# Reordering the second slot of each page step in the decode-attention pipeline across the tensor, scalar and vector engines

A Trainium2 kernel in raw Bass, reviewed for correctness before it was run.

## The reference

~~~python
import jax, jax.numpy as jnp
from jax import lax
import numpy as np
D_MODEL = 1024
BATCH = 1
SEQ = 512
DEPTH = 1
DEC_BATCH = 8
DEC_SEQ = 4
PAST_LEN = 4096
PAGE_SIZE = 128
D_PLE = 256
D_MIX = D_MODEL
H_A = 8
NOPE = 64
ROPE = 32
V_DIM = 64
Q_LORA = 384
KV_LORA = 256
ROPE_BASE = 10000.0
Q_BLOCK = 128
SCALE = (NOPE + ROPE) ** -0.5
H_B = 8
N_B = 64
DECAY_LORA = 64
ICLR_LORA = 64
LNX_EPS = 64e-5
W_A = H_A * V_DIM
W_B = H_B * N_B
EPS = 1e-6
NEG = -1e30
C_Q = 0
C_KV = C_Q + Q_LORA
C_KPE = C_KV + KV_LORA
C_GA = C_KPE + ROPE
C_GB = C_GA + W_A
C_SHIFT = C_GB + W_B
C_TOTAL = C_SHIFT + 3 * W_B + DECAY_LORA + ICLR_LORA
N_SHIFT = C_TOTAL - C_SHIFT
kernel_name = "hymba_mla_rwkv7_step"
def _rmsnorm(x, g):
    xf = x.astype(jnp.float32)
    y = xf * lax.rsqrt(jnp.mean(xf * xf, axis=-1, keepdims=True) + EPS)
    return (y * g).astype(x.dtype)
def _rope_tables(pos):
    inv = ROPE_BASE ** (-jnp.arange(0, ROPE, 2, dtype=jnp.float32) / ROPE)
    ang = pos.astype(jnp.float32)[:, None] * inv[None, :]
    return jnp.cos(ang), jnp.sin(ang)
def _apply_rope(x, cos, sin):
    x1, x2 = x[..., :ROPE // 2], x[..., ROPE // 2:]
    return jnp.concatenate([x1 * cos - x2 * sin, x2 * cos + x1 * sin], axis=-1).astype(x.dtype)
def _front(x, prev_proj, pos, norm_in, w_in, mu_shift, q_a_norm, w_uq, kv_a_norm, g_qn, g_qp, g_kp):
    xn = _rmsnorm(x, norm_in)
    p_all = jnp.einsum('btd,dc->btc', xn, w_in)
    cur = p_all[..., C_SHIFT:]
    prev = jnp.concatenate([prev_proj[:, None, :].astype(cur.dtype), cur[:, :-1]], axis=1)
    shifted = cur + (prev - cur) * mu_shift
    cos, sin = _rope_tables(pos)
    c_q = _rmsnorm(p_all[..., C_Q:C_KV], q_a_norm)
    c_kv = _rmsnorm(p_all[..., C_KV:C_KPE], kv_a_norm)
    q = jnp.einsum('btc,chd->bthd', c_q, w_uq)
    q_nope = _rmsnorm(q[..., :NOPE], g_qn)
    q_pe = _apply_rope(_rmsnorm(q[..., NOPE:], g_qp), cos[None, :, None], sin[None, :, None])
    k_pe = _apply_rope(_rmsnorm(p_all[..., C_KPE:C_GA], g_kp), cos[None], sin[None])
    gate_a = p_all[..., C_GA:C_GB]
    gate_b = p_all[..., C_GB:C_SHIFT]
    return xn, q_nope, q_pe, c_kv, k_pe, gate_a, gate_b, shifted
def _decompress(c_kv, w_ukv, g_kn):
    kv = jnp.einsum('btc,chd->bthd', c_kv, w_ukv)
    return _rmsnorm(kv[..., :NOPE], g_kn), kv[..., NOPE:]
def _attn_partial(qn, qp, kn, kp, v, mask):
    s = (jnp.einsum('bqhd,bkhd->bhqk', qn, kn) + jnp.einsum('bqhr,bkr->bhqk', qp, kp)).astype(jnp.float32) * SCALE
    if mask is not None:
        s = jnp.where(mask, s, NEG)
    m = jnp.max(s, axis=-1)
    e = jnp.exp(s - m[..., None])
    return m, jnp.sum(e, axis=-1), jnp.einsum('bhqk,bkhd->bhqd', e, v.astype(jnp.float32))
def _merge(p1, p2):
    m1, l1, a1 = p1
    m2, l2, a2 = p2
    m = jnp.maximum(m1, m2)
    s1, s2 = jnp.exp(m1 - m), jnp.exp(m2 - m)
    return m, l1 * s1 + l2 * s2, a1 * s1[..., None] + a2 * s2[..., None]
def _prompt_attention(qn, qp, kn, kp, v):
    B, T = qn.shape[0], qn.shape[1]
    kpos = jnp.arange(T)
    def block(i):
        start = i * Q_BLOCK
        qn_b = lax.dynamic_slice_in_dim(qn, start, Q_BLOCK, axis=1)
        qp_b = lax.dynamic_slice_in_dim(qp, start, Q_BLOCK, axis=1)
        qpos = start + jnp.arange(Q_BLOCK)
        mask = (kpos[None, :] <= qpos[:, None])[None, None]
        _, l, acc = _attn_partial(qn_b, qp_b, kn, kp, v, mask)
        return acc / l[..., None]
    o = lax.map(block, jnp.arange(T // Q_BLOCK))
    return jnp.transpose(o, (1, 0, 3, 2, 4)).reshape(B, T, W_A).astype(qn.dtype)
def _sample_attention(qn, qp, kn_new, kp_new, v_new, cache_ckv, cache_kpe, layer, page_table, w_ukv, g_kn):
    Bd, Tq = qn.shape[0], qn.shape[1]
    init = (jnp.full((Bd, H_A, Tq), NEG, jnp.float32), jnp.zeros((Bd, H_A, Tq), jnp.float32),
            jnp.zeros((Bd, H_A, Tq, V_DIM), jnp.float32))
    def step(carry, phys):
        c_blk = cache_ckv[layer, phys]
        kp_blk = cache_kpe[layer, phys]
        kn_blk, v_blk = _decompress(c_blk, w_ukv, g_kn)
        return _merge(carry, _attn_partial(qn, qp, kn_blk, kp_blk, v_blk, None)), None
    carry, _ = lax.scan(step, init, page_table.T)
    causal = (jnp.arange(Tq)[None, :] <= jnp.arange(Tq)[:, None])[None, None]
    _, l, acc = _merge(carry, _attn_partial(qn, qp, kn_new, kp_new, v_new, causal))
    o = acc / l[..., None]
    return jnp.transpose(o, (0, 2, 1, 3)).reshape(Bd, Tq, W_A).astype(qn.dtype)
def _wkv7_scan(r, w, k, v, kk, a, S0):
    xs = tuple(jnp.swapaxes(t.astype(jnp.float32), 0, 1) for t in (r, w, k, v, kk, a))
    def step(S, inp):
        r_t, w_t, k_t, v_t, kk_t, a_t = inp
        sa = jnp.einsum('bhvk,bhk->bhv', S, kk_t)
        S = S * w_t[:, :, None, :] - sa[..., None] * (kk_t * a_t)[:, :, None, :] + v_t[..., None] * k_t[:, :, None, :]
        return S, jnp.einsum('bhvk,bhk->bhv', S, r_t)
    S, y = lax.scan(step, S0.astype(jnp.float32), xs)
    return jnp.swapaxes(y, 0, 1), S
def _rwkv(shifted, gate_b, S0, w_decay0, w_decay_up, a0, w_iclr_up, k_k, k_a, r_k, lnx_w, lnx_b):
    B, T = shifted.shape[0], shifted.shape[1]
    hs = lambda t: t.reshape(B, T, H_B, N_B)
    r = shifted[..., 0:W_B]
    k = shifted[..., W_B:2 * W_B]
    v = shifted[..., 2 * W_B:3 * W_B]
    xw = shifted[..., 3 * W_B:3 * W_B + DECAY_LORA]
    xa = shifted[..., 3 * W_B + DECAY_LORA:]
    w_log = -jax.nn.softplus(-(w_decay0 + jnp.tanh(xw) @ w_decay_up).astype(jnp.float32)) - 0.5
    decay = jnp.exp(-jnp.exp(w_log))
    a = jax.nn.sigmoid((a0 + xa @ w_iclr_up).astype(jnp.float32))
    kk = hs(k * k_k).astype(jnp.float32)
    kk = kk / jnp.maximum(jnp.sqrt(jnp.sum(kk * kk, axis=-1, keepdims=True)), 1e-12)
    k_mod = hs(k.astype(jnp.float32) * (1.0 + (a - 1.0) * k_a))
    r_h, v_h = hs(r).astype(jnp.float32), hs(v).astype(jnp.float32)
    y, S = _wkv7_scan(r_h, hs(decay), k_mod, v_h, kk, hs(a), S0)
    mean = jnp.mean(y, axis=-1, keepdims=True)
    var = jnp.mean(jnp.square(y - mean), axis=-1, keepdims=True)
    y = ((y - mean) * lax.rsqrt(var + LNX_EPS)).reshape(B, T, W_B) * lnx_w + lnx_b
    bonus = jnp.sum(r_h * k_mod * r_k, axis=-1, keepdims=True) * v_h
    y = (y + bonus.reshape(B, T, W_B)) * jax.nn.silu(gate_b.astype(jnp.float32))
    return y.astype(shifted.dtype), S
def _back(x, o_a, gate_a, o_b, w_out, p_l, w_ple, ple_norm, w_ple_gate):
    mixed = jnp.concatenate([o_a * jax.nn.silu(gate_a), o_b], axis=-1)
    x1 = x + jnp.einsum('btc,cd->btd', mixed, w_out)
    g = jax.nn.sigmoid(jnp.einsum('btd,de->bte', _rmsnorm(x1, ple_norm), w_ple_gate))
    return x1 + jnp.einsum('btp,pd->btd', p_l, w_ple) * g
def setup_inputs(seed: int = 0) -> dict:
    key = jax.random.key(seed)
    ks = iter(jax.random.split(key, 48))
    f32 = jnp.float32
    nrm = lambda shape, scale: jax.random.normal(next(ks), shape, f32) * scale
    gain = lambda shape: 1.0 + nrm(shape, 0.05)
    n_pages = PAST_LEN // PAGE_SIZE
    n_used = DEC_BATCH * n_pages
    n_pool = n_used + max(n_used // 4, 1)
    perm = jax.random.permutation(next(ks), n_pool)
    page_table = perm[:n_used].reshape(DEC_BATCH, n_pages).astype(jnp.int32)
    return {
        "x_prompt": nrm((BATCH, SEQ, D_MODEL), 1.0),
        "x_sample": nrm((DEC_BATCH, DEC_SEQ, D_MODEL), 1.0),
        "p_prompt": nrm((DEPTH, BATCH, SEQ, D_PLE), 1.0),
        "p_sample": nrm((DEPTH, DEC_BATCH, DEC_SEQ, D_PLE), 1.0),
        "cache_ckv": nrm((DEPTH, n_pool, PAGE_SIZE, KV_LORA), 1.0),
        "cache_kpe": nrm((DEPTH, n_pool, PAGE_SIZE, ROPE), 1.0),
        "state_wkv": nrm((DEPTH, DEC_BATCH, H_B, N_B, N_B), 0.3),
        "state_shift": nrm((DEPTH, DEC_BATCH, D_MODEL), 1.0),
        "page_table": page_table,
        "norm_in": gain((DEPTH, D_MODEL)),
        "w_in": nrm((DEPTH, D_MODEL, C_TOTAL), D_MODEL ** -0.5),
        "mu_shift": jax.random.uniform(next(ks), (DEPTH, N_SHIFT), f32, 0.0, 1.0),
        "q_a_norm": gain((DEPTH, Q_LORA)),
        "w_uq": nrm((DEPTH, Q_LORA, H_A, NOPE + ROPE), Q_LORA ** -0.5),
        "kv_a_norm": gain((DEPTH, KV_LORA)),
        "w_ukv": nrm((DEPTH, KV_LORA, H_A, NOPE + V_DIM), KV_LORA ** -0.5),
        "g_q_nope": gain((DEPTH, NOPE)),
        "g_q_pe": gain((DEPTH, ROPE)),
        "g_k_nope": gain((DEPTH, NOPE)),
        "g_k_pe": gain((DEPTH, ROPE)),
        "w_decay0": jax.random.uniform(next(ks), (DEPTH, W_B), f32, -6.0, -1.0),
        "w_decay_up": nrm((DEPTH, DECAY_LORA, W_B), 0.1 * DECAY_LORA ** -0.5),
        "a0": nrm((DEPTH, W_B), 0.1),
        "w_iclr_up": nrm((DEPTH, ICLR_LORA, W_B), 0.5 * ICLR_LORA ** -0.5),
        "k_k": 0.85 + nrm((DEPTH, W_B), 0.05),
        "k_a": gain((DEPTH, W_B)),
        "r_k": nrm((DEPTH, H_B, N_B), 0.1),
        "lnx_w": gain((DEPTH, W_B)),
        "lnx_b": nrm((DEPTH, W_B), 0.01),
        "w_out": nrm((DEPTH, D_MIX, D_MODEL), D_MIX ** -0.5),
        "w_ple": nrm((DEPTH, D_PLE, D_MODEL), D_PLE ** -0.5),
        "ple_norm": gain((DEPTH, D_MODEL)),
        "w_ple_gate": nrm((DEPTH, D_MODEL, D_MODEL), D_MODEL ** -0.5),
    }
def reference(x_prompt, x_sample, p_prompt, p_sample, cache_ckv, cache_kpe, state_wkv, state_shift, page_table,
              norm_in, w_in, mu_shift, q_a_norm, w_uq, kv_a_norm, w_ukv, g_q_nope, g_q_pe, g_k_nope, g_k_pe,
              w_decay0, w_decay_up, a0, w_iclr_up, k_k, k_a, r_k, lnx_w, lnx_b, w_out, w_ple, ple_norm, w_ple_gate):
    B, T = x_prompt.shape[0], x_prompt.shape[1]
    Bd, Tq = x_sample.shape[0], x_sample.shape[1]
    pos_p = jnp.arange(T)
    pos_s = PAST_LEN + jnp.arange(Tq)
    y_p, y_s = x_prompt, x_sample
    ckv_pl, ckv_sl, kpe_pl, kpe_sl, wkv_pl, wkv_sl, sh_pl, sh_sl = [], [], [], [], [], [], [], []
    for i in range(DEPTH):
        front_w = (norm_in[i], w_in[i], mu_shift[i], q_a_norm[i], w_uq[i], kv_a_norm[i], g_q_nope[i], g_q_pe[i], g_k_pe[i])
        rwkv_w = (w_decay0[i], w_decay_up[i], a0[i], w_iclr_up[i], k_k[i], k_a[i], r_k[i], lnx_w[i], lnx_b[i])
        xn, qn, qp, ckv, kpe, ga, gb, sh = _front(y_p, jnp.zeros((B, N_SHIFT), y_p.dtype), pos_p, *front_w)
        kn, v = _decompress(ckv, w_ukv[i], g_k_nope[i])
        o_a = _prompt_attention(qn, qp, kn, kpe, v)
        o_b, S_p = _rwkv(sh, gb, jnp.zeros((B, H_B, N_B, N_B), jnp.float32), *rwkv_w)
        y_p = _back(y_p, o_a, ga, o_b, w_out[i], p_prompt[i], w_ple[i], ple_norm[i], w_ple_gate[i])
        ckv_pl.append(ckv); kpe_pl.append(kpe); wkv_pl.append(S_p); sh_pl.append(xn[:, -1])
        prev_proj = jnp.einsum('bd,dc->bc', state_shift[i], w_in[i][:, C_SHIFT:])
        xn_s, qn_s, qp_s, ckv_s, kpe_s, ga_s, gb_s, sh_s = _front(y_s, prev_proj, pos_s, *front_w)
        kn_s, v_s = _decompress(ckv_s, w_ukv[i], g_k_nope[i])
        o_a_s = _sample_attention(qn_s, qp_s, kn_s, kpe_s, v_s, cache_ckv, cache_kpe, i, page_table, w_ukv[i], g_k_nope[i])
        o_b_s, S_s = _rwkv(sh_s, gb_s, state_wkv[i], *rwkv_w)
        y_s = _back(y_s, o_a_s, ga_s, o_b_s, w_out[i], p_sample[i], w_ple[i], ple_norm[i], w_ple_gate[i])
        ckv_sl.append(ckv_s); kpe_sl.append(kpe_s); wkv_sl.append(S_s); sh_sl.append(xn_s[:, -1])
    ckv_prompt, ckv_sample = jnp.stack(ckv_pl), jnp.stack(ckv_sl)
    kpe_prompt, kpe_sample = jnp.stack(kpe_pl), jnp.stack(kpe_sl)
    wkv_prompt, wkv_sample = jnp.stack(wkv_pl), jnp.stack(wkv_sl)
    shift_prompt, shift_sample = jnp.stack(sh_pl), jnp.stack(sh_sl)
    return (y_p, y_s, ckv_prompt, ckv_sample, kpe_prompt, kpe_sample, wkv_prompt, wkv_sample, shift_prompt, shift_sample)
_drawn_inputs = setup_inputs
def setup_inputs(seed=0):
    import zlib
    import numpy as np
    out = dict(_drawn_inputs(seed))
    spreads = {}
    factors = {'cache_ckv': 6.372,
     'cache_kpe': 8.0,
     'q_a_norm': 8.0,
     'g_q_nope': 8.0,
     'g_q_pe': 8.0,
     'g_k_nope': 8.0,
     'w_decay_up': 8.0,
     'lnx_w': 3.437,
     'lnx_b': 23.926,
     'ple_norm': 22.5}
    for name, (base, spread) in spreads.items():
        noise = np.random.default_rng([zlib.crc32(name.encode()), seed]).standard_normal(out[name].shape)
        drawn = base * np.exp(spread * noise) if base else spread * noise
        out[name] = __import__('jax').numpy.asarray(drawn.astype(out[name].dtype))
    for name, factor in factors.items():
        out[name] = (out[name] * factor).astype(out[name].dtype)
    return out
~~~

## The kernel before

This version passed the check below.

Parts that the change does not touch are left out, as marked.

~~~python
import math
from contextlib import ExitStack
import concourse.bass as bass
from concourse import mybir
import numpy as np
F32 = mybir.dt.float32
I32 = mybir.dt.int32
U32 = mybir.dt.uint32
ALU = mybir.AluOpType
ACT = mybir.ActivationFunctionType
AX = mybir.AxisListType
P = 128
D = 1024
KD = D // P
TP, BS, TS = 512, 8, 4
NS = BS * TS
NT = TP // P + 1
TALL = TP + NS
TEXT = TALL + BS
PLE = 256
H, NOPE, ROPE, VD = 8, 64, 32, 64
HD = NOPE + ROPE
QL, KVL = 384, 256
PAST, PAGE = 4096, 128
EPS = 1e-6
SCALE = HD ** -0.5
LNX_EPS = 64e-5
NEG = -1e30
HN = 64
LN_EXP = "natural_log_exp_and_others"
PAIRS = H // 2
C_KV = QL
C_KPE = C_KV + KVL
C_GA = C_KPE + ROPE
C_GB = C_GA + H * VD
NAT = C_GB + H * HN
NRW = 3 * H * HN + 128
RWC = NRW // P
ROWS = {}
# ... lines 40 to 44 left out
NROWS = _at
COLS = {}
# ... lines 47 to 50 left out
NCOLS = _at
CONST = {}
# ... lines 53 to 92 left out
CONSTS = shape_constants()
NCONST = CONST["newmask"][0]
GT = 4
NPG = PAST // PAGE
STEPS = NPG // GT
NSTEP = BS * STEPS
GATHERED = 5 * STEPS
RING = 4
R_RING = 3
QH = H * TS
NORM, TURN, MISC = (0, 1), 2, 3
CHUNK_SLOTS = (NT - 1) * 17
SEQ_SLOTS = 24
LAT_SLOTS = 3 + 7 * (NT - 1) + 4
ATTN_SLOTS = 2 + H * (NT - 1)
PREP_SLOTS = 5
TAIL_SLOTS = NSTEP * GT + 1 - CHUNK_SLOTS - SEQ_SLOTS - LAT_SLOTS - ATTN_SLOTS - PREP_SLOTS
# ... lines 110 to 138 left out
def build(nc, io):
    top = ExitStack()
    with top:
        def kept_sems(*names):
            return [top.enter_context(nc.semaphore(n)) for n in names]
        stage_sems = []
        def sems(*names):
            stage_sems.extend(nc.alloc_semaphore(n) for n in names)
# ... lines 147 to 151 left out
        PS = top.enter_context(nc.psum_tensor("PS", [P, 8, 512], F32))
# ... lines 153 to 173 left out
        BT = place("BT", [P, PAIRS, TALL])
        kT = place("kT", [P, PAIRS, TALL])
        AR = place("AR", [P, PAIRS, 2, TALL])
# ... lines 177 to 221 left out
        V, A, G = dve_step.link, act_step.link, pool_step.link
# ... lines 223 to 237 left out
        HR = ROPE // 2
# ... lines 239 to 296 left out
        first_in, norm_in, aux_in, w_lat, table_in, pages_in = kept_sems("first_in", "norm_in", "aux_in", "w_lat", "table_in", "pages_in")
        x_in = kept_sems(*(f"x_in_{i}" for i in range(NT + 1)))
        w_in = sems("w_in_a", "w_in_b")
        x_stat, xn_ready, xT_ps, xT_act, xT_dve = sems(
            "x_stat", "xn_ready", "xT_ps", "xT_act", "xT_dve")
        (nat_ps, nat_act, nat_dve, group_ps, group_sb, sum_ps, sum_sb, rw_ps, cur_act, cur_dve, diff_ready, rw_done) = sems(
            "nat_ps", "nat_act", "nat_dve", "group_ps", "group_sb", "sum_ps", "sum_sb", "rw_ps", "cur_act", "cur_dve",
            "diff_ready", "rw_done")
        (l_rms, c_norm, ct_ps, ct_act, ct_dve, qkv_ps, q_sb, kv_sb, q_sq, k_sq, h_sum, h_rms, q_n, pe_n, kr_done, kh_done,
         qt_ps, qt_act, qt_dve, h_ref, qg_sb, wk_ps, wk_sb, qgt_ps, qgt_sb, qp_ps, qp_sb, qr_ps, qr_sb, sn_ps, sn_sb, snt_ps,
         pn_sh, pn_sb, pnt_ps, pnt_sb, av_ps, av_sb, wk_cut, tanh_done, z_ps, z_sb) = sems(*(
            "l_rms c_norm ct_ps ct_act ct_dve qkv_ps q_sb kv_sb q_sq k_sq h_sum h_rms q_n pe_n kr_done kh_done "
            "qt_ps qt_act qt_dve h_ref qg_sb wk_ps wk_sb qgt_ps qgt_sb qp_ps qp_sb qr_ps qr_sb sn_ps sn_sb snt_ps "
            "pn_sh pn_sb pnt_ps pnt_sb av_ps av_sb wk_cut tanh_done z_ps z_sb").split())
        SI = NT - 1
        s_rows = nat[0:NS, SI, :]
        shifts_out = 16 * (1 + BS)
        parts = ((0, TALL // 2), (TALL // 2, TALL))
        def big(b):
            return PS[:, b, 0:TALL // 2], PS[:, b + 1, 0:TALL // 2]
        ext_rows = tile_rows + [BS]
        HALF = TEXT // 2
        NM = NT - 1
        NU = 4 * NM
        NFIRST = CONST["lnscale"][0] + 1
        (slot_taken, k_ps, k_sb, tn_sb, rp_ps, no_ps, no_sb, red_sb,
         ri_sb, scale_sb, scale_ps, np_sb, top_sb, al_sb, eq_sb, ew_ps, ew_sb, vv_ps, acc_sb, dve_a) = kept_sems(*(
            "slot_taken k_ps k_sb tn_sb rp_ps no_ps no_sb red_sb "
            "ri_sb scale_sb scale_ps np_sb top_sb al_sb eq_sb ew_ps ew_sb vv_ps acc_sb dve_a").split())
        c_in = [kept_sems(*(f"c_in{half}{x}" for x in range(RING))) for half in "ab"]
        block_in = kept_sems("block_in_a", "block_in_b")
        late_in = kept_sems("late_in_a", "late_in_b")
        lo_sb, hi_sb = kept_sems("lo_sb", "hi_sb")
        r_in = kept_sems("r_in0", "r_in1", "r_in2")
        slots = [(u, t) for u in range(NSTEP) for t in range(GT)]
        at_v, at_t = slice(0, KVL + 1), slice(0, P)
        def of_half(u, half):
            return c_ring[:, u % RING, 2 * half:2 * half + 2, 0:KVL]
        def gathered(u):
            return u >= GATHERED
        def page_numbers(u):
            b, j = divmod(u, STEPS)
            return [nc.sync.value_load(pages[0:1, (j * BS + b) * GT + x:(j * BS + b) * GT + x + 1])
                    for x in range(GT // 2 if gathered(u) else GT)]
        def latent_pages(u, page):
            for x, number in enumerate(page):
                nc.sync.dma_start(c_ring[:, u % RING, x, 0:KVL],
                                  io["cache_ckv"][bass.ds(number, 1)].rearrange("o p c -> (o p) c")
                                  ).then_inc(c_in[x // 2][u % RING], 16)
        def blocks_of(u, half):
            if half == 1 and gathered(u):
                nc.sync.wait_ge(late_in[u % 2], 32 * ((u - GATHERED) // 2 + 1))
            else:
                nc.sync.wait_ge(c_in[half][u % RING], 32 * (u // RING + 1))
            for j in range(4):
                nc.sync.dma_start(blocks[32 * j:32 * j + 32, half, :], of_half(u, half)[:, :, 64 * j:64 * j + 64]
                                  ).then_inc(block_in[half], 16)
        def pages_sp():
            sp = nc.sync
            for u in range(NSTEP):
                page = page_numbers(u)
                if u >= RING:
                    sp.wait_ge(vv_ps, u - RING + 1)
                    sp.sem_inc(slot_taken, 1)
                if u >= ahead_pages:
                    latent_pages(u, page)
                yield
                if u >= 1:
                    if u >= 2:
                        sp.wait_ge(lo_sb, u - 1)
                    blocks_of(u, 0)
                    if u >= 2:
                        sp.wait_ge(hi_sb, u - 1)
                    blocks_of(u, 1)
                yield
        def pages_pool():
            pool = nc.gpsimd
            rows_of = io["cache_kpe"].rearrange("n (p t) c -> (n p) (t c)", t=GT)
            for u in range(NSTEP):
                b, j = divmod(u, STEPS)
                if u >= R_RING:
                    pool.wait_ge(tn_sb, u - R_RING + 1)
                nc.gpsimd.indirect_dma_start(r_ring[:, u % R_RING, :], None, rows_of,
                                             bass.IndirectOffsetOnAxis(ap=group_rows[:, j * BS + b:j * BS + b + 1], axis=0)
                                             ).then_inc(r_in[u % R_RING], 16)
                yield
                if gathered(u):
                    pool.wait_ge(vv_ps, u - RING + 1)
                    pool.wait_ge(hi_sb, u - 2)
                    for x in (2, 3):
                        at = (j * BS + b) * GT + x
                        nc.gpsimd.indirect_dma_start(c_ring[:, u % RING, x, 0:KVL], None,
                                                     io["cache_ckv"].rearrange("n p c -> (n p) c"),
                                                     bass.IndirectOffsetOnAxis(ap=token_rows[:, at:at + 1], axis=0)
                                                     ).then_inc(late_in[u % 2], 16)
                    yield
        def pages_requested(slot):
            if slot <= PREP_SLOTS:
                return R_RING
            return min(NSTEP, slot // GT + R_RING) + max(0, min(NSTEP, (slot + 6) // GT + 1) - GATHERED)
        def by_token(k):
            return (c_T[:, 0, k, :].rearrange("d (t s p) -> d t s p", t=GT, s=GT),
                    PS[:, TURN, :].rearrange("d (t p s) -> d t s p", t=GT, s=GT))
        def pages_pe():
            pe = nc.tensor
            def turn_first(k):
                if k == 0:
                    for half in range(2):
                        pe.wait_ge(c_in[half][0], 32)
                else:
                    pe.wait_ge(k_sb, 1)
                for t in range(GT):
                    mm = pe.transpose(PS[:, TURN, t * P:(t + 1) * P], dims_of(c_ring[:, 0, t, 0:KVL], k), ident)
                mm.then_inc(k_ps, 1)
            def dots(u):
                pe.wait_ge(tn_sb, u + 1)
                if u >= 1:
                    pe.wait_ge(hi_sb, u)
                if u >= 2:
                    pe.wait_ge(top_sb, u - 1)
                at = u % 2 * 2 * P
                for t in range(GT):
                    pe.matmul(PS[t * QH:(t + 1) * QH, TURN, at:at + P], q_rope[:, u // STEPS, t, :], r_T[:],
                              start=True, stop=True)
                for k in range(2):
                    for t in range(GT):
                        mm = pe.matmul(PS[t * QH:(t + 1) * QH, TURN, at + P:at + 2 * P], qp[:, k, u // STEPS, :],
                                       c_T[:, u % 2, k, t * P:(t + 1) * P], start=(k == 0), stop=(k == 1))
                mm.then_inc(rp_ps, 1)
            def turn_scale(u):
                pe.wait_ge(scale_sb, u + 1)
                if u >= 1:
                    pe.wait_ge(acc_sb, u)
                pe.transpose(PS[:, MISC, at_t], rep[:], ident).then_inc(scale_ps, 1)
            def turn_weights(u):
                pe.wait_ge(eq_sb, u + 1)
                pe.transpose(PS[:, MISC, at_t], ew_q[:], ident).then_inc(ew_ps, 1)
            def values(u):
                pe.wait_ge(ew_sb, u + 1)
                for t in range(GT):
                    mm = pe.matmul(PS[t * QH:(t + 1) * QH, MISC, at_v], ew[:, t * QH:(t + 1) * QH],
                                   c_ring[:, u % RING, t, :], start=True, stop=True)
                mm.then_inc(vv_ps, 1)
            def norms(u, t):
                v = u * GT + t
                if t == 0:
                    if u == 0:
                        pe.wait_ge(k_sb, 2)
                    else:
                        pe.wait_ge(lo_sb, u)
                if t == 2 and u >= 1:
                    pe.wait_ge(hi_sb, u)
                if v >= 2:
                    pe.wait_ge(red_sb, v - 1)
                for k in range(2):
                    mm = pe.matmul(PS[:, NORM[v % 2], :], c_T[:, u % 2, k, t * P:(t + 1) * P], wk[:, k], start=(k == 0),
                                   stop=(k == 1))
                mm.then_inc(no_ps, 1)
            turn_first(0)
            yield
            turn_first(1)
            yield
            for u, t in slots:
                if t == 0 and u >= 2:
                    turn_weights(u - 2)
                if t == 1:
                    dots(u)
                    if u >= 2:
                        values(u - 2)
                if t == 2 and u >= 1:
                    turn_scale(u - 1)
                norms(u, t)
                yield
            turn_weights(NSTEP - 2)
            yield
            values(NSTEP - 2)
            yield
            turn_scale(NSTEP - 1)
            yield
            turn_weights(NSTEP - 1)
            yield
            values(NSTEP - 1)
            yield
        def pages_act():
            act = nc.scalar
            def turned_first():
                act.wait_ge(k_ps, 1)
                nc.scalar.copy(*by_token(0)).then_inc(k_sb, 1)
            def dotted(u):
                act.wait_ge(rp_ps, u + 1)
                if u >= 2:
                    act.wait_ge(eq_sb, u - 1)
                nc.scalar.copy(score_s[:, u % 2, :], PS[:, TURN, u % 2 * 2 * P + P:u % 2 * 2 * P + 2 * P]).then_inc(np_sb, 1)
            def square(u, t):
                v = u * GT + t
                act.wait_ge(no_ps, v + 1)
                nc.scalar.activation(PS[:, NORM[v % 2], :], PS[:, NORM[v % 2], :], ACT.Square).then_inc(no_sb, 1)
            def roots(u):
                act.wait_ge(red_sb, u * GT + GT)
                nc.scalar.activation(rms[:, 0, :], ssq[:, u % 2, :], ACT.Ln, scale=1.0 / NOPE, bias=con("eps")
                                     ).then_inc(ri_sb, 1)
                act.wait_ge(ri_sb, u * 2 + 1)
                nc.scalar.activation(rms[:, 0, :], rms[:, 0, :], ACT.Exp, scale=-0.5).then_inc(ri_sb, 1)
            def weights(u):
                act.wait_ge(top_sb, u + 1)
                if u >= 1:
                    act.wait_ge(acc_sb, u)
                    act.wait_ge(ew_ps, u)
                nc.scalar.activation(ms[:, 3:4], ms[:, 2:3], ACT.Exp).then_inc(al_sb, 1)
                nc.scalar.activation(ew_q[:].rearrange("x (p s) -> x s p", s=GT),
                                     score_s[:, u % 2, :].rearrange("x (s p) -> x s p", s=GT), ACT.Exp, bias=ms[:, 1:2],
                                     scale=-1.0).then_inc(eq_sb, 1)
            def turned_weights(u):
                act.wait_ge(ew_ps, u + 1)
                if u >= 1:
                    act.wait_ge(vv_ps, u)
                nc.scalar.copy(ew[:], PS[:, MISC, at_t]).then_inc(ew_sb, 1)
            turned_first()
            yield
            yield
            for u, t in slots:
                if t == 0:
                    if u >= 2:
                        turned_weights(u - 2)
                    if u >= 1:
                        roots(u - 1)
                if t == 1:
                    dotted(u)
                if t == 3 and u >= 1:
                    weights(u - 1)
                square(u, t)
                yield
            turned_weights(NSTEP - 2)
            yield
            roots(NSTEP - 1)
            yield
            weights(NSTEP - 1)
            yield
            turned_weights(NSTEP - 1)
            yield
        def pages_dve():
            dve = nc.vector
            score_n = [0]
            def LA(ins):
                score_n[0] += 1
                ins.then_inc(dve_a, 1)
                dve.wait_ge(dve_a, score_n[0])
            def turned_first():
                dve.wait_ge(k_ps, 2)
                dve.tensor_copy(*by_token(1)).then_inc(k_sb, 1)
            def turned_blocks(u, half):
                dve.wait_ge(block_in[half], 64 * u)
                dve.transpose(c_T[:, u % 2, :, 2 * half * P:2 * (half + 1) * P].rearrange("d x (t s p) -> d s t x p", t=2, s=GT),
                              blocks[:, half, :].rearrange("p (s t c x) -> p s t x c", s=GT, t=2, x=2)
                              ).then_inc((lo_sb, hi_sb)[half], 1)
            def turned_r(u):
                dve.wait_ge(r_in[u % R_RING], 16 * (u // R_RING + 1))
                if u >= 1:
                    dve.wait_ge(rp_ps, u)
                dve.transpose(r_T[:], r_ring[:, u % R_RING, :]).then_inc(tn_sb, 1)
            def reduce(u, t):
                v = u * GT + t
                dve.wait_ge(no_sb, v + 1)
                dve.tensor_reduce(ssq[:, u % 2, t * H:(t + 1) * H], PS[:, NORM[v % 2], :].rearrange("p (h c) -> p h c", h=H),
                                  AX.X, ALU.add).then_inc(red_sb, 1)
            def scales(u):
                wide = [P, GT * H, TS]
                y, tmp = rms[:, 0, :], rms[:, 1, :]
                dve.wait_ge(ri_sb, u * 2 + 2)
                LA(dve.tensor_tensor(tmp, y, y, ALU.mult))
                LA(dve.scalar_tensor_tensor(out=tmp, in0=ssq[:, u % 2, :], scalar=EPS * NOPE, in1=tmp, op0=ALU.add, op1=ALU.mult))
                LA(dve.tensor_scalar(tmp, tmp, -0.5 / NOPE, 1.5, ALU.mult, ALU.add))
                dve.tensor_tensor(rep[:].rearrange("p (x t) -> p x t", t=TS),
                                  y.rearrange("p (x o) -> p x o", o=1).to_broadcast(wide),
                                  tmp.rearrange("p (x o) -> p x o", o=1).to_broadcast(wide), ALU.mult).then_inc(scale_sb, 1)
            def score(u):
                nm, sc, at = nmax[:, u // STEPS:u // STEPS + 1], score_s[:, u % 2, :], u % 2 * 2 * P
                dve.wait_ge(rp_ps, min(u + 2, NSTEP))
                dve.wait_ge(np_sb, u + 1)
                dve.wait_ge(scale_ps, u + 1)
                LA(dve.tensor_tensor(sc, sc, PS[:, MISC, at_t], ALU.mult))
                if u >= 1:
                    dve.wait_ge(eq_sb, u)
                LA(dve.tensor_tensor_reduce(out=sc, in0=sc, in1=PS[:, TURN, at:at + P], scale=1.0, scalar=nm, op0=ALU.add,
                                            op1=ALU.min, accum_out=ms[:, 1:2]))
                dve.tensor_tensor(ms[:, 2:3], ms[:, 1:2], nm, ALU.subtract).then_inc(top_sb, 1)
                dve.wait_ge(top_sb, u + 1)
                LA(dve.tensor_copy(nm, ms[:, 1:2]))
            def merge(u):
                b = u // STEPS
                dve.wait_ge(vv_ps, u + 1)
                dve.wait_ge(al_sb, u + 1)
                dve.scalar_tensor_tensor(out=acc[:, b, :], in0=acc[:, b, :], scalar=ms[:, 3:4],
                                         in1=PS[:, MISC, at_v], op0=ALU.mult, op1=ALU.add).then_inc(acc_sb, 1)
            yield
            turned_first()
            turned_r(0)
            dve.memset(c_ring[:, :, :, KVL:KVL + 1], 1.0)
            yield
            for u, t in slots:
                ahead = u + 1 < NSTEP
                if t == 0:
                    if u >= 1:
                        turned_blocks(u, 1)
                        scales(u - 1)
                if t == 1 and u >= 2:
                    merge(u - 2)
                if t == 2 and u >= 1:
                    score(u - 1)
                if t == 3 and ahead:
                    turned_blocks(u + 1, 0)
                reduce(u, t)
                if t == 1 and ahead:
                    turned_r(u + 1)
                yield
            merge(NSTEP - 2)
            yield
            scales(NSTEP - 1)
            yield
            score(NSTEP - 1)
            yield
            merge(NSTEP - 1)
            yield
        whole_slots = len(slots) + 1
        on_sp = Stream(pages_sp(), lambda slot: 4 if slot <= PREP_SLOTS else min(2 * NSTEP, (slot + 6) // GT + (slot + 3) // GT + 2))
        on_pool = Stream(pages_pool(), pages_requested)
        on_pe, on_act, on_dve = (Stream(f(), lambda slot: slot) for f in (pages_pe, pages_act, pages_dve))
        DC = float(np.exp(-0.5))
        sg, aa = AR[:, :, 0, :], BT
        qkv_at = weights_at
        place = Region(nc, weights_at, weights_at + 4 * (QL // P * H * HD + KVL // P * H * (NOPE + VD)))
        even = [place(n + "_0", [P, TALL]) for n in ("lp", "pc", "ip", "pp", "kk", "rn", "tt")]
        reset = place("reset", [P, TALL])
        place = Region(nc, ct_at, lora_at)
        odd = [place(n + "_1", [P, TALL]) for n in ("lp", "pc", "kk", "rn", "tt")]
        place = Region(nc, sq_at, weights_at)
        odd += [place(n + "_1", [P, TALL]) for n in ("ip", "pp")]
        rk = [place(f"rk_{x}", [P, TALL]) for x in range(2)]
        lp, pc, ip, pp, kk, rn, tt = zip(even, [odd[x] for x in (0, 1, 5, 6, 2, 3, 4)])
        place = Region(nc, sq_at_, t1_at + 4 * NT * D)
        omka = place("omka", [P, PAIRS])
        (lp_done, lpm_done, pc_done, ip_done, pp_done, sq_done, tt_done, kr_sb, n2_ps, n2_sb, rn_done,
         kk_done, km_done, rkk_done, bt_done, end_sb, bonus_ps, pool_prep) = sems(
            "lp_done", "lpm_done", "pc_done", "ip_done", "pp_done", "sq_done", "tt_done", "kr_sb",
            "n2_ps", "n2_sb", "rn_done", "kk_done", "km_done", "rkk_done", "bt_done", "end_sb", "bonus_ps", "pool_prep")
        N2, BONUS = 5, 7
        with nc.Block() as block:
            @block.sync
            def _(sp):
                def tile_in(i):
                    sp.dma_start(xn[:, i, :], io["x_prompt"][i * P:(i + 1) * P, :]).then_inc(x_in[i], 16)
                def weights(n):
                    wide = io["w_in"].rearrange("(k p) c -> p k c", p=P)
                    at = 0
                    for c0, width in chunks[n]:
                        sp.dma_start(w_ring[:, n % 2, :, at:at + width], wide[:, :, c0:c0 + width]).then_inc(w_in[n % 2], 16)
                        at += width
                tile_in(0)
                weights(0)
                for i in range(1, NT - 1):
                    tile_in(i)
                sp.dma_start(xn[0:NS, NT - 1, :], io["x_sample"]).then_inc(x_in[NT - 1], 16)
                sp.dma_start(stx[:], io["state_shift"]).then_inc(x_in[NT], 16)
                weights(1)
                sp.wait_ge(xn_ready, NT)
                store(sp, io["shift_prompt"], xn[P - 1:P, NT - 2, :])
                for b in range(BS):
                    store(sp, io["shift_sample"][b:b + 1, :], xn[b * TS + TS - 1:b * TS + TS, NT - 1, :])
                sp.wait_ge(stored, shifts_out)
                for n in range(2, len(chunks)):
                    if n < 6:
                        sp.wait_ge(nat_ps, NM * (n - 1))
                        sp.wait_ge(group_ps, n - 1)
                    else:
                        sp.wait_ge(rw_ps, sum(c <= n - 2 for c in chunk_of))
                    weights(n)
                    if n == 5:
                        sp.wait_ge(xT_ps, NT + 1)
                        sp.dma_start(pages[:], io["page_table"].to_broadcast([P, BS * NPG])).then_inc(pages_in, 16)
                        sp.wait_ge(c_norm, 1)
                        store(sp, io["ckv_sample"], s_rows[:, C_KV:C_KPE])
                        sp.wait_ge(kr_done, 1)
                        store(sp, io["kpe_sample"], s_rows[:, C_KPE:C_GA])
                sp.wait_ge(pages_in, 16)
                sp.wait_ge(rw_ps, sum(c <= len(chunks) - 2 for c in chunk_of))
                for u in range(ahead_pages):
                    latent_pages(u, page_numbers(u))
                sp.wait_ge(rw_ps, RWC)
                on_sp.go(PREP_SLOTS)
                sp.wait_ge(stored, stores[0])
            @block.scalar
            def _(act):
                act.preload_act_table_set(LN_EXP)
                act.dma_start(cst[:, 0:NFIRST], io["consts"][:, 0:NFIRST]).then_inc(first_in, 16)
                act.dma_start(norm_row[:], io["rows"][:, 0:D].to_broadcast([P, D])).then_inc(norm_in, 16)
                act.wait_ge(first_in, 16)
                def squares(i):
                    n = tile_rows[i]
                    act.wait_ge(x_in[i], 16)
                    A(nc.scalar.activation(junk[0:n, :], xn[0:n, i, :], ACT.Square, accum_out=stat[0:n, i, 0:1]))
                    A(nc.scalar.activation(stat[0:n, i, 1:2], stat[0:n, i, 0:1], ACT.Ln, scale=1.0 / D,
                                           bias=con("eps", n)))
                    nc.scalar.activation(stat[0:n, i, 2:3], stat[0:n, i, 1:2], ACT.Exp, scale=-0.5).then_inc(x_stat, 1)
                def turned(i):
                    n = ext_rows[i]
                    act.wait_ge(xT_ps, i + 1)
                    nc.scalar.copy(xnT[:, 0:4, i * P:i * P + n] if i < NT else xnT[:, 0:4, TALL:TEXT],
                                   PS[:, 4 + 2 * (i % 2), :].rearrange("p (k t) -> p k t", k=4)[:, :, 0:n]
                                   ).then_inc(xT_act, 1)
                def projected(u):
                    c, i = divmod(u, NM)
                    w = NAT // 4
                    act.wait_ge(nat_ps, u + 1)
                    nc.scalar.copy(nat[:, i, c * w:(c + 1) * w], PS[:, u % 4, 0:w]).then_inc(nat_act, 1)
                def grouped(c):
                    act.wait_ge(group_ps, c + 1)
                    if c >= 1:
                        act.wait_ge(sum_ps, c)
                    nc.scalar.copy(part_s[:], PS[:, 4 + 2 * (c % 2), 0:NAT // 4]).then_inc(group_sb, 1)
                squares(0)
                turned(0)
                squares(1)
                squares(2)
                turned(1)
                m0, mn = CONST["newmask"]
                act.dma_start(cst[:, NFIRST:NCONST], io["consts"][:, NFIRST:NCONST]).then_inc(table_in, 16)
                act.dma_start(cols[:], io["cols"]).then_inc(table_in, 16)
                projected(0)
                squares(3)
                turned(2)
                squares(4)
                turned(3)
                projected(2)
                turned(4)
                turned(5)
                act.dma_start(w_lora[0:64, :], io["w_decay_up"]).then_inc(aux_in, 16)
                act.dma_start(w_lora[64:128, :], io["w_iclr_up"]).then_inc(aux_in, 16)
                act.dma_start(rows[:], io["rows"][:, g0:g1].to_broadcast([P, g1 - g0])).then_inc(aux_in, 16)
                act.dma_start(wuq[:], io["w_uq"].rearrange("(k p) c -> p k c", p=P)).then_inc(w_lat, 16)
                act.dma_start(wukv[:], io["w_ukv"].rearrange("(p k) c -> p k c", k=2)).then_inc(w_lat, 16)
                act.dma_start(newmask[:], io["consts"][:, m0:m0 + mn]).then_inc(w_lat, 16)
                grouped(0)
                for u in range(4, NU, 2):
                    projected(u)
                    if u % NM == 2:
                        grouped(u // NM)
                def latent_roots():
                    act.wait_ge(sum_sb, 4)
                    for x, (c0, w) in enumerate(spans):
                        A(nc.scalar.activation(sqq[:, 0:w], s_rows[:, c0:c0 + w], ACT.Square, scale=float(w) ** -0.5,
                                               accum_out=ls[:, 0, x:x + 1]))
                    A(nc.scalar.activation(ls[:, 1, :], ls[:, 0, :], ACT.Ln, bias=con("eps", NS)))
                    nc.scalar.activation(ls[:, 1, :], ls[:, 1, :], ACT.Exp, scale=-0.5).then_inc(l_rms, 1)
                    act.wait_ge(w_lat, 48)
                    act.wait_ge(stored, shifts_out)
                    act.wait_ge(xT_ps, NT + 1)
                    nope = wukv[:].rearrange("p k (h c) -> p k h c", h=H)[:, :, :, 0:NOPE]
                    nc.scalar.copy(wk[:].rearrange("p k (h c) -> p k h c", h=H), nope).then_inc(wk_cut, 1)
                def latents():
                    act.wait_ge(ct_ps, 1)
                    nc.scalar.copy(cT[:, 0:3, :], PS[:, 4, 0:3 * NS].rearrange("p (k t) -> p k t", k=3)).then_inc(ct_act, 1)
                    act.wait_ge(wk_ps, 1)
                    nc.scalar.copy(wkT[:].rearrange("p j c -> p (j c)"), PS[:, 6:8, :].rearrange("p b c -> p (b c)")).then_inc(wk_sb, 1)
                def queries():
                    act.wait_ge(qkv_ps, 1)
                    nc.scalar.copy(q_s[:, 0:4 * HD], PS[0:NS, 4, 0:4 * HD])
                    nc.scalar.copy(q_s[:, 4 * HD:8 * HD], PS[0:NS, 5, 0:4 * HD]).then_inc(q_sb, 1)
                    act.wait_ge(q_sb, 1)
                    nc.scalar.activation(heads_of(sqq[:], HD)[:, :, 0:NOPE], heads_of(q_s[:], HD)[:, :, 0:NOPE], ACT.Square,
                                         scale=NOPE ** -0.5)
                    nc.scalar.activation(heads_of(sqq[:], HD)[:, :, NOPE:HD], heads_of(q_s[:], HD)[:, :, NOPE:HD], ACT.Square,
                                         scale=ROPE ** -0.5).then_inc(q_sq, 1)
                    act.wait_ge(kv_sb, 1)
                    nc.scalar.activation(sqk[:], kn_s[:], ACT.Square, scale=NOPE ** -0.5).then_inc(k_sq, 1)
                    act.wait_ge(h_sum, 1)
                    A(nc.scalar.activation(hs_[:, 1], hs_[:, 0], ACT.Ln, bias=con("eps", NS)))
                    nc.scalar.activation(hs_[:, 1], hs_[:, 1], ACT.Exp, scale=-0.5).then_inc(h_rms, 1)
                def sigmoids(j):
                    act.wait_ge(z_ps, j + 1)
# ... lines 776 to 1186 left out
            def _(pe):
# ... lines 1188 to 1201 left out
                def project(u):
# ... lines 1203 to 1211 left out
                    for k in range(KD):
                        mm = pe.matmul(PS[:, u % 4, 0:w], xnT[:, k, i * P:(i + 1) * P], w_ring[:, c % 2, k, 0:w],
                                       start=(k == 0), stop=(k == KD - 1))
                        if c == 0 and k == KD // 2 - 1:
                            turn(i + 1)
                    mm.then_inc(nat_ps, 1)
# ... lines 1218 to 1353 left out
                for p in range(RWC):
# ... lines 1355 to 1359 left out
                    for part, (t0, t1) in enumerate(((0, HALF), (HALF, TEXT))):
                        for k in range(KD):
                            mm = pe.matmul(PS[:, 2 * (p % 2) + part, 0:t1 - t0], w_ring[:, wc % 2, k, at_:at_ + P],
                                           xnT[:, k, t0:t1], start=(k == 0), stop=(k == KD - 1))
                        if part == 0 and p in (4, 5):
                            gate_sums(2 * p - 7)
                        if part == 0 and p == 7:
                            new_scores()
                            sums(0)
                        if part == 0 and p == 8:
                            new_weights()
                            sums(1)
                        if part == 0 and p in (11, 12):
                            bonuses(p - 9)
                    mm.then_inc(rw_ps, 1)
# ... lines 1375 to 1427 left out
        NP = NT - 1
        SIDE = 4
# ... lines 1430 to 1481 left out
        HALVES = slice(0, HN), slice(HN, P)
# ... lines 1483 to 1775 left out
        SI = NT - 1
# ... lines 1777 to 2360 left out
        NUN = len(units)
        NPT = NT - 1
        OUT_M, OUT_O, OUT_N, OUT_G = 4, 6, 0, 2
# ... lines 2364 to 2373 left out
        with nc.Block() as block:
# ... lines 2375 to 2624 left out
            def _(dve):
# ... lines 2626 to 2683 left out
                def given(i, x=0, n=1):
                    cols_ = slice(x * (D // n), (x + 1) * (D // n))
                    dve.wait_ge(pl_ps, i + 1)
                    dve.wait_ge(g_sb, i + x + 1)
                    if i >= 1 and x == 0:
                        dve.wait_ge(y_out, 16 * i)
                    dve.tensor_tensor(yo[:, cols_], wide_of(pl_bank(i))[:, cols_], sgate[:, cols_], ALU.mult).then_inc(yo_a, 1)
# ... lines 2691 to 2759 left out
            def _(act):
# ... lines 2761 to 2793 left out
                def gated(i, x=0, n=1):
                    cols_ = slice(x * (D // n), (x + 1) * (D // n))
                    act.wait_ge(g_ps, i + x + 1)
                    if i >= 1 and x == 0:
                        act.wait_ge(yo_a, i)
                    nc.scalar.activation(sgate[:, cols_], wide_of(g_bank(i))[:, cols_], ACT.Sigmoid).then_inc(g_sb, 1)
# ... lines 2800 to 2843 left out
_OUTS = [("y_prompt", (TP, D)), ("y_sample", (NS, D)), ("ckv_prompt", (TP, KVL)), ("ckv_sample", (NS, KVL)),
         ("kpe_prompt", (TP, ROPE)), ("kpe_sample", (NS, ROPE)), ("wkv_prompt", (H, HN, HN)),
         ("wkv_sample", (BS, H, HN, HN)), ("shift_prompt", (1, D)), ("shift_sample", (BS, D))]
_SHAPES = [(1, TP, D), (BS, TS, D), (1, 1, TP, KVL), (1, BS, TS, KVL), (1, 1, TP, ROPE), (1, BS, TS, ROPE),
# ... lines 2848 to 2865 left out
def program(nc, arrays):
    io = {k: nc.dram_tensor("in_" + k, v.shape, mybir.dt.from_np(v.dtype), kind="ExternalInput").ap()
          for k, v in arrays.items()}
    for k, shape in _OUTS:
        io[k] = nc.dram_tensor("out_" + k, shape, F32, kind="ExternalOutput").ap()
# ... lines 2871 to 2880 left out
~~~

## The change

In slot `t == 1` of every step, the key-norm matmul, its squaring and its reduction now go ahead of the score matmuls, the value matmuls, the score copy and the merge. The norm chain of PE, ACT and DVE then starts at once and does not queue behind `dots(u)` and `values(u - 2)`. Each moved item stays in its slot and keeps its own semaphore waits, so the slot counts and the SP and Pool streams are unchanged.

~~~diff
--- before.py
+++ after.py
@@ -458,15 +458,15 @@
             yield
             for u, t in slots:
                 if t == 0 and u >= 2:
                     turn_weights(u - 2)
+                if t == 2 and u >= 1:
+                    turn_scale(u - 1)
+                norms(u, t)
                 if t == 1:
                     dots(u)
                     if u >= 2:
                         values(u - 2)
-                if t == 2 and u >= 1:
-                    turn_scale(u - 1)
-                norms(u, t)
                 yield
             turn_weights(NSTEP - 2)
             yield
             values(NSTEP - 2)
@@ -519,13 +519,13 @@
                     if u >= 2:
                         turned_weights(u - 2)
                     if u >= 1:
                         roots(u - 1)
-                if t == 1:
-                    dotted(u)
                 if t == 3 and u >= 1:
                     weights(u - 1)
                 square(u, t)
+                if t == 1:
+                    dotted(u)
                 yield
             turned_weights(NSTEP - 2)
             yield
             roots(NSTEP - 1)
@@ -598,17 +598,18 @@
                 if t == 0:
                     if u >= 1:
                         turned_blocks(u, 1)
                         scales(u - 1)
-                if t == 1 and u >= 2:
-                    merge(u - 2)
                 if t == 2 and u >= 1:
                     score(u - 1)
                 if t == 3 and ahead:
                     turned_blocks(u + 1, 0)
                 reduce(u, t)
-                if t == 1 and ahead:
-                    turned_r(u + 1)
+                if t == 1:
+                    if u >= 2:
+                        merge(u - 2)
+                    if ahead:
+                        turned_r(u + 1)
                 yield
             merge(NSTEP - 2)
             yield
             scales(NSTEP - 1)
~~~

## The check

The check is the build for the chip, then a run in the instruction-level simulator with its race detector on. The run must end, and the outputs must be finite and agree with the reference within bounds. The ways it can end:

A. it passes
B. a data race: two accesses to the same memory (SBUF, PSUM or DRAM) that nothing orders, a PSUM bank conflict among them
C. a semaphore race: a wait that different increments can meet, or an increment or clear that is not ordered with a wait and can change what the wait sees
D. deadlock or hang: instructions wait on each other for ever, whether the build finds the cycle, the simulator stops, or the run times out
E. NaN or inf turns up in an output or on the way
F. wrong values: finite, but they differ from the reference by more than the check allows
G. a read of memory that was never written or still holds another tile's data, or an access out of bounds
H. the build refuses the kernel: no space, an operand or instruction that the hardware rules do not allow, or a check of the builder such as low-precision accumulation
I. the chip stops the program with an error

## The review, before the run

The change moves work only inside slot (u,1). The new orders are:
- PE: `norms(u,1)`, `dots(u)`, `values(u-2)`.
- ACT: `square(u,1)`, `dotted(u)`.
- DVE: `reduce(u,1)`, `merge(u-2)`, `turned_r(u+1)`.

What matters is which orderings the old positions supplied without an explicit wait.

**Deadlock.**
- `norms(u,1)` needs `red_sb >= 4u`, which `reduce(u-1,3)` gives, and the low half of `c_T`, already awaited at t=0.
- `dots(u)` needs `tn_sb >= u+1` from DVE slot (u-1,1), `hi_sb >= u` from DVE slot (u,0), and `top_sb >= u-1` from DVE slot (u-1,2).
- `values(u-2)` needs `ew_sb >= u-1` from ACT slot (u,0).
- `merge(u-2)` needs `vv_ps >= u-1` and `al_sb >= u-1`. Nothing ahead of those producers waits for DVE's slot (u,1).
- `turn_scale(u-1)` needs `acc_sb >= u-1`, one slot later. No cycle appears, and the tail is unchanged.

**Counts.** Every increment still occurs once per trip on the same engine. Yields are unmoved, so the `Stream` targets hold.

**NORM banks.** `norms` waits `red_sb >= v-1`, `square` waits `no_ps`, and `reduce` waits `no_sb`. Safe.

**MISC bank.**
- `values(u-2)` follows `turned_weights(u-2)` through `ew_sb`.
- `merge` follows `vv_ps`, and `turn_scale(u-1)` follows `acc_sb`.
- `turn_weights(u-1)` follows `eq_sb`, hence `top_sb`, hence the score read. Safe.

**SBUF.**
- `r_T`: `turned_r(u+1)` waits `rp_ps >= u+1`.
- `c_T`: rewritten in slot (u,3), after `score(u-1)` waited `rp_ps >= u+1`, so `dots(u-1)` is finished.
- `score_s`: `dotted(u)` waits `eq_sb >= u-1`, and `score(u-1)` uses the other half.
- `ms[:, 3:4]`: `weights(u-1)` waits `acc_sb >= u-1`.
- `c_ring` and `ew`: both are still released by `vv_ps`.

**TURN bank, PE against the readers.**
- `dots(u+1)` follows `norms(u+1,1)`, which needs `red_sb >= 4u+4`. That covers `reduce(u,3)`, hence `square(u,3)`, hence the earlier `dotted(u)`.
- `score(u-1)` waits for `dots(u)`, and `dots(u+1)` waits `top_sb >= u`. Safe.

**TURN bank, ACT against DVE: least trusted.** Both engines read bank 2 on all 128 partitions. `dotted(u)` copies columns from `u % 2 * 2 * P + P`. `score(u-1)` reads `PS[:, TURN, at:at + P]` in the other 256-column half.

Take u=2. `dotted(2)` reads columns 128:256, and `score(1)` reads 256:384.

Before the change, `dotted(2)` preceded `square(2,1)`. That brings `no_sb` to 10, which `reduce(2,1)` awaits ahead of `score(1)`. The two reads were therefore ordered, though no line says so.

After the change, `square(2,1)` raises `no_sb` to 10 before `dotted(2)` runs. `score(1)` waits only for these:
- `rp_ps >= 3`, which is `dots(2)`;
- `np_sb >= 2`, which is `dotted(1)`, not `dotted(2)`;
- `scale_ps >= 2`, which traces back to `scales(1)` and `merge(0)`.

None of these covers `dotted(2)`. In the other direction, `dotted(2)` waits `rp_ps >= 3` and `eq_sb >= 1`, neither of which follows `score(1)`. The first increment that covers `dotted(2)` in this chain is `no_sb = 11`, awaited by `reduce(2,2)` after the score. By these waits alone the pair is unordered from u=1 onward.

The Trainium skill's page "PSUM — Partial Sum Buffer" states that two engines in one bank and quadrant collide even at disjoint columns, and that a ScalarE read against a VectorE read counts. The bytes differ and neither access writes, so a detector limited to pairs with a write would stay silent. One that follows the bank rule would report the pair. Typical timing puts the copy well before the score read, but no semaphore enforces it. Raising the `np_sb` wait in `score` to `min(u + 2, NSTEP)` would close the gap.

**Numerics, layouts, first writes.** Operands, shapes and matmul start flags are untouched. If the run ends, the values should match.

Chances: A 40%, B 53%, C 2%, D 2%, E 0.5%, F 1%, G 0.5%, H 0.5%, I 0.5%.

Forecast: B

## The result

The version failed with a data race.

~~~text
PsumBankConflict: PSUM bank conflict (core 0): DVE READ(PS) and the earlier Activation READ(PS) both use PSUM bank 2, partitions 0-31, and nothing orders them: the earlier instruction is Activation instruction #140 and engine DVE is only synchronized with Activation instructions through #139. Two engines may not access one 2048-byte PSUM bank within the same 32-partition quadrant at the same time, reads included and whether or not their bytes overlap (here partitions 0-127 on Activation and 0-127 on DVE): the bank is one single-ported RAM per partition and the hardware does not arbitrate. On trn2 the NEFF runs to completion and NRT reports TRAINIUM_NC_ERROR_TYPE_PSUM_COLLISION (NRT_EXEC_COMPLETED_WITH_ERR, code 1004), a colliding read can return corrupted data and a colliding Activation or DVE write is mostly dropped; measured for every pairing of a PE write, an Activation read or write and a DVE read or write in one block, clean across quadrants and across banks. Order the two with a semaphore wait, or put them on different banks. (neuron-cc's scheduler fences such pairs, in a pass concourse does not run; Tile serializes the accesses to each PSUM bank.)
Prior Instruction I-6740 : ACT TensorCopy wait:S[rp_ps]>=2 out=[dt.float32@score_s_74_set+128:[[256, 128], [1, 128]]] in=[dt.float32@PS_set+1408:[[4096, 128], [1, 128]]]  update:S[np_sb]++1
Current Instruction I-7767 : DVE TENSOR_TENSOR_REDUCE_ADD_MIN wait:S[dve_a]>=4 out=[dt.float32@score_s_74_set:[[256, 128], [1, 128]], dt.float32@ms_78_set+1:[[4, 128], [1, 1]]] in=[dt.float32@score_s_74_set:[[256, 128], [1, 128]], dt.float32@PS_set+1024:[[4096, 128], [1, 128]], dt.float32@nmax_68_set:[[8, 128], [1, 1]], 1] isa_opcode=174 verify=True op_name=TENSOR_TENSOR_REDUCE_ADD_MIN rd1_en=True subdim=0 shape=CustomDveShape.TTSS imm2=0.0 row=1 perf_max=0 stateful=False 
~~~

## The repair

A later version passed the same check. Against the failing version:

~~~diff
--- before.py
+++ after.py
@@ -566,19 +566,19 @@
                 LA(dve.tensor_tensor(tmp, y, y, ALU.mult))
                 LA(dve.scalar_tensor_tensor(out=tmp, in0=ssq[:, u % 2, :], scalar=EPS * NOPE, in1=tmp, op0=ALU.add, op1=ALU.mult))
                 LA(dve.tensor_scalar(tmp, tmp, -0.5 / NOPE, 1.5, ALU.mult, ALU.add))
                 dve.tensor_tensor(rep[:].rearrange("p (x t) -> p x t", t=TS),
                                   y.rearrange("p (x o) -> p x o", o=1).to_broadcast(wide),
                                   tmp.rearrange("p (x o) -> p x o", o=1).to_broadcast(wide), ALU.mult).then_inc(scale_sb, 1)
             def score(u):
                 nm, sc, at = nmax[:, u // STEPS:u // STEPS + 1], score_s[:, u % 2, :], u % 2 * 2 * P
                 dve.wait_ge(rp_ps, min(u + 2, NSTEP))
-                dve.wait_ge(np_sb, u + 1)
+                dve.wait_ge(np_sb, min(u + 2, NSTEP))
                 dve.wait_ge(scale_ps, u + 1)
                 LA(dve.tensor_tensor(sc, sc, PS[:, MISC, at_t], ALU.mult))
                 if u >= 1:
                     dve.wait_ge(eq_sb, u)
                 LA(dve.tensor_tensor_reduce(out=sc, in0=sc, in1=PS[:, TURN, at:at + P], scale=1.0, scalar=nm, op0=ALU.add,
                                             op1=ALU.min, accum_out=ms[:, 1:2]))
                 dve.tensor_tensor(ms[:, 2:3], ms[:, 1:2], nm, ALU.subtract).then_inc(top_sb, 1)
                 dve.wait_ge(top_sb, u + 1)
                 LA(dve.tensor_copy(nm, ms[:, 1:2]))
~~~

## Why

**The pair.** The ACT copy in the message waits `rp_ps>=2`, writes `score_s` at offset 128 and reads `PS` at offset 1408. `dotted(u)` waits `rp_ps >= u + 1`, so u = 1. Bank 2 begins at 1024, and 1408 is column 384 of it, which is `u % 2 * 2 * P + P` for u = 1.

The DVE instruction is the `tensor_tensor_reduce` of `score(0)`. It uses `score_s` at offset 0 and `PS` at 1024, so `at` is 0. Its `dve_a>=4` also fits: `scales(0)` makes three `LA` calls and `score(0)` makes one before it. `dotted(1)` stands in slot (1,1) and `score(0)` in slot (1,2). They read columns 384:512 and 0:128 of one bank on partitions 0-127.

**The order that was lost.** Before the change, ACT ran `dotted(1)` and then `square(1,1)`. That square has v = 5 and brings `no_sb` to 6. `reduce(1,1)` on DVE waits `dve.wait_ge(no_sb, v + 1)`, that is 6, one slot before `score(0)`. DVE was therefore behind `dotted(1)`, though the wait was written for bank `NORM[v % 2]`.

The change puts `square(u, t)` ahead of `if t == 1: dotted(u)`. Now `no_sb` reaches 6 before the copy. The waits of `score(0)` do not replace what was lost:
- `rp_ps >= 2` covers `dots(1)` on PE.
- `np_sb >= 1` covers `dotted(0)` only.
- `scale_ps >= 1` covers `turn_scale(0)`, which nothing ties to `dotted(1)`.

The message says that DVE is synchronized with Activation through #139 and that the copy is #140. No yield stands between `square(1,1)` and `dotted(1)`, so #139 fits that square. In the other direction, `dotted(1)` waits only `rp_ps >= 2`, which does not follow `score(0)`.

**The repair.** One line does it: `dve.wait_ge(np_sb, min(u + 2, NSTEP))`. The copy of `dotted(u + 1)` itself carries `.then_inc(np_sb, 1)`, so u + 2 means that copy has finished reading the bank. For u = 0 the wait is 2, which is exactly `dotted(1)`. At u = NSTEP - 1 no later copy exists, and the `min` keeps the wait reachable.

No cycle is added. `dotted(u + 1)` needs `rp_ps >= u + 2`, for which `score(u)` already waited. It also needs `eq_sb >= u` from `weights(u - 1)`, which is earlier on ACT. This is a cure: it adds a real completion wait between the two accesses and hides nothing from the checker. The repaired version passed.

**What has nothing to do with it.** The repair leaves every line of the change in place: `norms` ahead of `dots` and `values` on PE, and `reduce` ahead of `merge` on DVE. By the code, the ACT swap alone loses the order, since `reduce(u, 1)` precedes `score(u - 1)` in both versions. Neither the ACT swap alone nor the other two hunks alone was run. Restoring the old ACT order should also restore the old ordering; not run.

**Not settled.** The message names one pair. By the code the same gap recurs for `dotted(u)` and `score(u - 1)` at later u; the run stopped at the first. Nothing shows how close in time the two reads came, or what the extra wait costs.

## On a chip

It could do harm if the two reads overlap in time: the run could end with status 1004 and a colliding read could return wrong scores, although neither access writes the bank. This rests on the Trainium skill's page "PSUM — Partial Sum Buffer", which reports ScalarE-read against VectorE-read collisions at disjoint columns, and on the tool message. Nothing shown says whether the two reads would overlap at this kernel's timing.

## The review in hindsight

The forecast was right, and the review named the exact pair. The deciding step was asking what had ordered the two reads of bank 2 before the change, and finding that the order came through `no_sb` "though no line says so". It then went through three waits of `score(1)` and saw that `np_sb >= 2` means `dotted(1)`, "not `dotted(2)`". Its list left out `dve.wait_ge(eq_sb, u)`, here `eq_sb >= 1`; `weights(0)` raises that in ACT slot (1,3), ahead of `dotted(2)`, so that wait does not cover the copy either.

It worked the case at u = 2, while the message reports the first instance, `dotted(1)` with `score(0)`. Its statement "unordered from u=1 onward" covers that. The wait it proposed, `min(u + 2, NSTEP)`, is the line of the repair.

The 40% left on A came from doubt whether the detector counts read against read in one bank. The result settles that it does.

## What to carry to other kernels

When instructions on one engine are swapped, list what each semaphore increment used to cover: a wait on the later instruction may also be what orders the compute instructions issued earlier on that engine (it does not cover DMAs issued from that engine). A wait written for one buffer may be the only thing that separates accesses to another.

For PSUM, check this per bank and 32-partition quadrant, and include pairs of reads by ScalarE and VectorE at different columns. Where such a pair relies on a neighbour's wait, wait on the increment of the access itself.
